# A change to a kernel

A Trainium2 kernel in Tile. Each change is traced through the code before it is run; then its result is given, and at the end why.

## The inputs

From the reference program:

~~~python
D_MODEL = 1024
BATCH = 1
SEQ = 2048
DEPTH = 1
N_META = 16
D_MIX = D_MODEL
GLA_HEADS = 4
GLA_DK = D_MIX // 4 // GLA_HEADS
GLA_DV = D_MIX // 2 // GLA_HEADS
GLA_RANK = 16
GLA_TAU = 16.0
GLA_CHUNK = 64
GLA_PAD = GLA_CHUNK - N_META
SWA_HEADS = 8
SWA_KV_HEADS = 2
SWA_GROUP = SWA_HEADS // SWA_KV_HEADS
SWA_HD = D_MIX // 2 // SWA_HEADS
SWA_WINDOW = 128
SWA_BLOCK = 128
ROPE_DIM = SWA_HD // 4
ROPE_THETA = 500000.0
D_FF = 4 * D_MODEL
EPS = 1e-5
IN_SIZES = (GLA_HEADS * GLA_DK,
            GLA_HEADS * GLA_DK,
            GLA_HEADS * GLA_DV,
            GLA_HEADS * GLA_DV,
            GLA_RANK,
            SWA_HEADS * SWA_HD,
            SWA_KV_HEADS * SWA_HD,
            SWA_KV_HEADS * SWA_HD)
D_IN = sum(IN_SIZES)
kernel_name = "hybrid_gla_swa_sink_meta_layer"
_drawn_inputs = setup_inputs
def setup_inputs(seed: int = 0) -> dict:
    key = jax.random.key(seed)
    ks = jax.random.split(key, 14)
    f32 = jnp.float32
    nrm = lambda k, shape, s: jax.random.normal(k, shape, f32) * s
    return {
        "x": nrm(ks[0], (BATCH, SEQ, D_MODEL), 1.0),
        "meta_tokens": nrm(ks[1], (N_META, D_MODEL), 1.0),
        "norm_mix_w": 1.0 + nrm(ks[2], (DEPTH, D_MODEL), 0.02),
        "w_in": nrm(ks[3], (DEPTH, D_MODEL, D_IN), D_MODEL ** -0.5),
        "w_gate_up": nrm(ks[4], (DEPTH, GLA_RANK, GLA_HEADS * GLA_DK), GLA_RANK ** -0.5),
        "b_gate": nrm(ks[5], (DEPTH, GLA_HEADS * GLA_DK), 0.1),
        "gla_norm_w": 1.0 + nrm(ks[6], (DEPTH, GLA_DV), 0.02),
        "sinks": nrm(ks[7], (DEPTH, SWA_HEADS), 1.0),
        "w_out": nrm(ks[8], (DEPTH, D_MIX, D_MODEL), D_MIX ** -0.5),
        "norm_ff_w": 1.0 + nrm(ks[9], (DEPTH, D_MODEL), 0.02),
        "w_ff1": nrm(ks[10], (DEPTH, D_MODEL, D_FF), D_MODEL ** -0.5),
        "w_ff2": nrm(ks[11], (DEPTH, D_FF, D_MODEL), D_FF ** -0.5),
        "final_norm_w": 1.0 + nrm(ks[12], (D_MODEL,), 0.02),
    }
def setup_inputs(seed=0):
    import zlib
    import numpy as np
    out = dict(_drawn_inputs(seed))
    spreads = {}
    factors = {'norm_mix_w': 3.112,
     'b_gate': 2.82,
     'gla_norm_w': 6.356,
     'sinks': 64.0,
     'norm_ff_w': 10.108,
     'final_norm_w': 8.265}
    for name, (base, spread) in spreads.items():
        noise = np.random.default_rng([zlib.crc32(name.encode()), seed]).standard_normal(out[name].shape)
        drawn = base * np.exp(spread * noise) if base else spread * noise
        out[name] = __import__('jax').numpy.asarray(drawn.astype(out[name].dtype))
    for name, factor in factors.items():
        out[name] = (out[name] * factor).astype(out[name].dtype)
    return out
~~~

## The kernel

This version passes the check below. Parts that the changes do not touch are left out, as marked.

~~~python
import contextlib
import numpy as np
import concourse.bass as bass
import concourse.tile as tile
from concourse import mybir
F32 = mybir.dt.float32
F32R = mybir.dt.float32r
U8 = mybir.dt.uint8
U32 = mybir.dt.uint32
AF = mybir.ActivationFunctionType
ALU = mybir.AluOpType
PSUM = bass.MemoryType.PSUM
DRAM = bass.MemoryType.DRAM
P = 128
D = 1024
L = 2048
KT = 8
NM = 16
NB = 512
TB = L // NB
HALF = 1024
FF = 4096
EPS = 1e-5
# ... lines 24 to 33 stand in the diff
def two(t):
    return t.rearrange("p (k c) -> p k c", k=2)
class Layer:
    def __init__(self, tc, a, out):
        self.tc, self.nc, self.a, self.out = tc, tc.nc, a, out
    def consts(self, cp):
        nc, a = self.nc, self.a
        t = cp.tile([P, 39], F32, name="vecs", tag="vecs")
        nc.sync.dma_start(out=t, in_=a["vecs"])
        self.nmix, self.nff, self.nfin = t[:, 0:8], t[:, 8:16], t[:, 16:24]
# ... lines 44 to 49 left out
    def warm_up(self, n=12):
        ps = self.px.tile([P, NB], F32, name="warm", tag="sx")
        for _ in range(n):
            self.nc.tensor.matmul(ps[:, :P], lhsT=self.ones, rhs=self.ones, start=True, stop=True)
    def more_consts(self):
# ... lines 55 to 64 left out
        nc.vector.tensor_scalar(self.nsink, self.sinks, -1.0, None, ALU.mult)
    def rsqrt(self, pool, src, n, scale, out, parts=P):
# ... lines 67 to 69 left out
        nc.scalar.activation(y, src, AF.Ln, bias=self.eps[:parts], scale=scale)
        self.exped = nc.scalar.activation(y, y, AF.Exp, scale=-0.5)
        nc.vector.scalar_tensor_tensor(t, src, EPS / scale, y, ALU.add, ALU.mult)
        nc.vector.scalar_tensor_tensor(t, t, -0.5 * scale, y, ALU.mult, ALU.mult)
        return nc.vector.scalar_tensor_tensor(out, t, 1.5, y, ALU.add, ALU.mult)
# ... lines 75 to 82 left out
    def rstd_bc(self, acc, n=NB, last=None):
        nc = self.nc
        ps = self.px.tile([P, NB], F32, name="psn", tag="sx")[:, :n]
        nc.tensor.matmul(ps, lhsT=self.ones, rhs=acc, start=True, stop=last is None)
        if last is not None:
            nc.tensor.matmul(ps, lhsT=self.ones, rhs=last, start=False, stop=True)
        return self.rsqrt_of(ps, n)
    def rsqrt_of(self, ps, n=NB):
        rb = self.np_.tile([P, NB], F32, name="rb", tag="rb", bufs=3)[:, :n]
        self.normed = self.rsqrt(self.np_, ps, n, 1.0 / D, rb), self.exped
# ... lines 93 to 102 left out
        raw = wp.tile([P, 1024], F32, name="raw", tag="raw")[:, :n]
# ... lines 104 to 118 left out
    def unit(self, name, dt=F32R, pool=None):
        pool = pool or self.ap_
        return pool.tile([P, 1024], dt, name=name, tag=pool.name)
    def pair(self, name, dt=F32R, pool=None):
        t = self.unit(name, dt, pool)
        return t[:, :NB], t[:, NB:]
    def halves(self, name, dt, keep=None):
        rest = []
        def half():
            if not rest:
                t = self.unit(name, dt)
                if keep is not None:
                    keep.append(t)
                rest.extend((t[:, :NB], t[:, NB:]))
            return rest.pop(0)
        return half
    def split_scaled(self, src, w, hl):
        nc = self.nc
        h, l = hl
        nc.scalar.activation(h, src, AF.Copy, scale=w)
        nc.vector.scalar_tensor_tensor(l, src, w, h.bitcast(F32), ALU.mult, ALU.subtract)
    def mm3(self, ps, wh, wl, ah, al, first, last, skip=False):
# ... lines 141 to 143 left out
        nc.tensor.matmul(ps, lhsT=wh, rhs=al, start=False, stop=last, skip_group_check=skip)
# ... lines 145 to 154 left out
    def meta_prep(self, cp):
# ... lines 156 to 163 left out
        for kt in range(KT):
            t = self.mp.tile([P, 48], F32R, name=f"um{kt}", tag=f"um{kt}")
            nc.vector.tensor_scalar(t, self.ones[:, :48], 0.0, None, ALU.mult)
# ... lines 167 to 170 left out
        for kt in range(KT // 2):
            t = self.mp.tile([P, 48], F32R, name=f"umd{kt}", tag=f"umd{kt}")
            nc.vector.tensor_scalar(t, self.ones[:, :48], 0.0, None, ALU.mult)
            lo, d = xm[:, KT + kt, :], xm[:, 2 * KT + kt, :]
            nc.vector.tensor_scalar(lo, xm[:, kt, :], self.nmix[:, kt : kt + 1], None, ALU.mult)
            k2 = kt + KT // 2
            nc.vector.scalar_tensor_tensor(d, xm[:, k2, :], self.nmix[:, k2 : k2 + 1], lo, ALU.mult, ALU.subtract)
# ... lines 178 to 186 left out
    def rope(self, sp, raw, out, cs, n):
# ... lines 188 to 190 left out
        nc.vector.tensor_tensor(sw, sw, cs[:, 1, :], ALU.mult)
        nc.vector.tensor_tensor(out, raw, cs[:, 0, :], ALU.mult)
        nc.vector.tensor_tensor(out, out, sw, ALU.add)
    def in_prep(self, blk, between=()):
# ... lines 195 to 197 left out
        for kt in range(0, KT, 2):
            x = self.xp.tile([P, 1024], F32, name="x", tag="x")
            nc.sync.dma_start(out=x, in_=a["x"][blk, :, kt : kt + 2, :].rearrange("p k c -> p (k c)"))
            for k in range(2):
# ... lines 202 to 204 left out
                self.sumsq_add(xk, acc, kt + k, fast=blk > 0 or kt + k > 5)
# ... lines 206 to 209 left out
    def meta_features(self, f, w, sp):
# ... lines 211 to 219 left out
        nc.vector.tensor_tensor(dst, dst, self.rbm, ALU.mult)
        if f == F_SK:
            self.rope(sp, dst, dst, self.csm, NM)
    def evac(self, blk, f, ps, rb, cs, sp):
        nc = self.nc
        st = sp.tile([P, NB], F32, name="st", tag="st", bufs=3)
        if f <= F_SQ:
            self.rope(sp, ps, st, cs, NB)
        elif F_Q <= f < F_K:
            nc.vector.scalar_tensor_tensor(st, ps, 0.125, rb, ALU.mult, ALU.mult)
        else:
            nc.vector.tensor_tensor(st, ps, rb, ALU.mult)
        if F_SQ <= f < F_Q:
            dst = self.feat[blk].rearrange("(h g d) f c -> h g d f c", h=2, g=4)[:, f - F_SQ, :, F_SQ:F_Q, :]
            for h in range(2):
                nc.sync.dma_start(out=dst[h].rearrange("d t c -> t d c"), in_=st[64 * h : 64 * h + 64])
        else:
            nc.sync.dma_start(out=self.feat[blk, :, f, :], in_=st)
    def load_cs(self, kind, blk, rb, sp):
        t = sp.tile([P, 2, NB], F32, name="cs", tag="cs", bufs=2)
        self.nc.sync.dma_start(out=t, in_=self.a["cs"][kind, blk])
        self.nc.vector.tensor_tensor(t, t, rb.unsqueeze(1).to_broadcast([P, 2, NB]), ALU.mult)
# ... lines 242 to 251 left out
    def first_proj(self, sp, wp, pp):
# ... lines 253 to 255 left out
        pss = [[pool.tile([P, NB], F32, name="psd", tag=tag) for _ in feats] for pool, tag in ((self.pd, "d"), (pp, "e"))]
# ... lines 257 to 264 left out
            t = wp.tile([P, 768], F32, name="raw", tag="w0", bufs=4)
# ... lines 266 to 289 left out
        raw = {}
# ... lines 291 to 319 left out
        def rest(nxt):
            next(nxt)
            rb.append(self.rstd_bc(accs[1]))
            self.after = self.normed
# ... lines 324 to 331 left out
            for _ in nxt:
                pass
            return rt
        return u, rb, rest
    def in_proj(self, hf, sp, pools=None):
# ... lines 337 to 365 left out
        def values(ch):
# ... lines 367 to 369 left out
            for j0 in range(0, 8, 2):
                pss = [self.pd.tile([P, NB], F32, name="psd", tag="d")[:, :VH] for _ in range(2)]
# ... lines 372 to 383 left out
                    st = sp.tile([P, NB], F32, name="st", tag="st", bufs=3)[:, :VH]
# ... lines 385 to 389 left out
        first, last = range(F_Q, F_Q + 3), range(NFEAT - 3, NFEAT)
        if pools:
            u, rb, rest = self.first_proj(sp, *pools)
# ... lines 393 to 431 left out
        else:
            last = [10, 11]
# ... lines 434 to 440 left out
    def quarters(self, u, rt, sp, cover):
# ... lines 442 to 451 left out
        def scale(t, name, k0):
            for k in range(2):
                c = t[name][:, k * NB : (k + 1) * NB]
                nc.scalar.activation(c, c, AF.Copy, scale=self.nmix[:, k0 + k : k0 + k + 1])
# ... lines 456 to 474 left out
        def rest(n, name):
# ... lines 476 to 488 left out
        for _ in cover:
# ... lines 490 to 513 left out
    def value_quarters(self, q, ws, ops, rt, sp, later):
# ... lines 515 to 580 left out
            st = sp.tile([P, NB], F32, name="st", tag="st", bufs=3)[:, :VH]
# ... lines 582 to 587 left out
        at = 2
# ... lines 589 to 597 left out
        one, two, three = {}, {}, {}
# ... lines 599 to 783 left out
    def swa_load(self, b, sp):
        nc = self.nc
        blk, j = b // 4, b % 4
# ... lines 787 to 821 left out
        for _ in range(START):
# ... lines 823 to 878 left out
        st = sp.tile([P, 8, 4], F32, name="sst", tag="sst", bufs=2)
# ... lines 880 to 956 left out
        nc.scalar.activation(out, out, AF.Exp, scale=-1.0)
# ... lines 958 to 989 left out
    def block_decays(self, e):
        nc = self.nc
        at, n = 0, 512
        factor = {}
        s = 1
        while s <= 64:
            factor[s] = e[:, at : at + n]
            pairs = e[:, at : at + n].rearrange("p (n two) -> p n two", two=2)
# ... lines 998 to 1001 left out
        nc.scalar.activation(e[:, : at + n], e[:, : at + n], AF.Exp, scale=1.0 / 16.0)
        return factor
    def decayed_keys(self, gp, B, k, n):
        nc = self.nc
        kt = gp.tile([P, 2, P], F32, name="kt", tag="r", bufs=1)[:, :, :n]
        nc.vector.tensor_tensor(kt, B[:, :, n - 1 : n].to_broadcast([P, 2, n]), B, ALU.subtract)
        nc.scalar.activation(kt, kt, AF.Exp, scale=1.0 / 16.0)
        nc.vector.tensor_tensor(kt, kt, k, ALU.mult)
# ... lines 1010 to 1031 left out
    def gla(self, gp):
# ... lines 1033 to 1041 left out
        front, last = self.gla_front(gp, self.gla_gates(0, gp)), L // 256 - 1
# ... lines 1043 to 1058 left out
        for _ in gates:
            pass
        B = g[:, 1]
        for hp in range(2):
            nc.vector.tensor_tensor_scan(B[:, hp, :], self.ones[:, :NM], g[:, 0, hp, :], 0.0, ALU.mult, ALU.add)
# ... lines 1064 to 1079 left out
        for c in range(last + 1):
            if c < last:
# ... lines 1082 to 1084 left out
            outs = yield from self.gla_pair(c, gp, now, outs, state if c == 0 else iter(()), c < last)
            now = self.next
        for _ in outs:
# ... lines 1088 to 1096 left out
    def gla_front(self, gp, lr):
# ... lines 1098 to 1102 left out
        for _ in gates:
            pass
# ... lines 1105 to 1109 left out
    def gla_level(self, s, qpad, k, AT, factor):
# ... lines 1111 to 1113 left out
        for j in range(2):
            for hp in range(2):
                ql = qpad[:, :, hp, j * P : (j + 1) * P].rearrange("p h (n two s) -> p h n two s", two=2, s=s)
# ... lines 1117 to 1121 left out
        f = factor[s].rearrange("p (n two) -> p n two", two=2)
        kv = k.rearrange("p a (n two s) -> p (a n) two s", two=2, s=s)[:, :, 0, :]
        nc.vector.tensor_tensor(kv, kv, f[:, :, 1:2].to_broadcast([P, n, s]), ALU.mult)
        qv = qpad.rearrange("p h a (n two s) -> p h (a n) two s", two=2, s=s)[:, :, :, 1, :]
        nc.vector.tensor_tensor(qv, qv, f[:, :, 0:1].unsqueeze(1).to_broadcast([P, 2, n, s]), ALU.mult)
# ... lines 1127 to 1133 left out
        av = AT.rearrange("p h (n two s) -> p h n two s", two=2, s=s)
        mk = self.lmask[:, li, :].rearrange("p (n s) -> p n s", s=s)
        nc.vector.copy_predicated(
            av[:, :, :, 1, :], mk.unsqueeze(1).to_broadcast([P, 8, 64 // s, s]),
            ps.rearrange("p (h n s) -> p h n s", h=8, s=s),
        )
    def gla_pair(self, c, gp, now, outs, state, more):
# ... lines 1141 to 1152 left out
        nc.vector.tensor_tensor(qkp, q, k, ALU.mult)
        nc.vector.tensor_tensor(q, q, factor[1].rearrange("p (a n) -> p a n", a=2), ALU.mult)
# ... lines 1155 to 1168 left out
        for h in range(4):
            nc.scalar.activation(AT[:, h, :], self.ident, AF.Copy, scale=dg[:, h : h + 1])
        yield
        next(outs, None)
        for h in range(4, 8):
            nc.scalar.activation(AT[:, h, :], self.ident, AF.Copy, scale=dg[:, h : h + 1])
# ... lines 1175 to 1209 left out
    def gla_out(self, b, gp, AT, qB, kT, v, eB):
# ... lines 1211 to 1218 left out
        st = gp.tile([P, 2, 4], F32, name="gst", tag="gst")
# ... lines 1220 to 1223 left out
        nc.vector.tensor_scalar(vv, st[:, 0, :], 1.0 / P, EPS, ALU.mult, ALU.add)
        nc.scalar.activation(y, vv, AF.Ln)
        nc.scalar.activation(y, y, AF.Exp, scale=-0.5)
        nc.vector.tensor_tensor(t, y, y, ALU.mult)
        nc.vector.scalar_tensor_tensor(t, t, -0.5, vv, ALU.mult, ALU.mult)
        nc.vector.scalar_tensor_tensor(st[:, 1, :], t, 1.5, y, ALU.add, ALU.mult)
        nc.vector.tensor_tensor(
            o, po.rearrange("p (h c) -> p h c", h=4), st[:, 1, :].unsqueeze(2).to_broadcast([P, 4, P]), ALU.mult
# ... lines 1232 to 1234 left out
        for hp in range(2):
            scaled = nc.scalar.activation(self.S[:, hp, :], self.S[:, hp, :], AF.Copy, scale=eB[:, hp, :])
# ... lines 1237 to 1247 left out
        with self.tc.issue_after(scaled.ins), self.tc.issue_after(added.ins):
            self.log_sigmoid(rf, sg)
            nc.scalar.activation(sg, sg, AF.Exp)
            nc.vector.tensor_tensor(sg, sg, rf, ALU.mult)
# ... lines 1252 to 1255 left out
        nc.vector.scalar_tensor_tensor(sg, pt, self.gn, sg, ALU.mult, ALU.mult)
        nc.sync.dma_start(out=self.mix[b // 4, :, 0:4, cols], in_=sg.rearrange("p (a b) -> p a b", a=4))
        self.done_g = b + 1
    def load_mix(self, blks, mx, pool=None):
        nc = self.nc
        for i, blk in enumerate(blks):
            self.need_mix(4 * blk + 4)
            mx.append([])
            for kt in range(0, KT, 2):
                t = self.wp.tile([P, 1024], F32, name="mx", tag="raw")
                nc.sync.dma_start(out=t, in_=self.mix[blk, :, kt : kt + 2, :].rearrange("p k c -> p (k c)"))
                yield
                for k in range(2):
# ... lines 1269 to 1272 left out
                    mx[i].append((h, l))
                yield
    def start_mix(self, blks, pool=None):
        mx = []
        return self.load_mix(blks, mx, pool), mx
    def out_proj(self, blk, mx, halloc, acc, after=None, ws=()):
        nc, a = self.nc, self.a
        hs = []
        for m in range(KT):
            w = ws[m] if m < len(ws) else self.split_w(a["wo"][m].rearrange("p k c -> p (k c)"), key=("wo", m))
            h = halloc()
            nc.sync.dma_start(out=h, in_=a["x"][blk, :, m, :])
            ps = yield from self.product(w, lambda k: mx[k])
# ... lines 1286 to 1294 left out
    def trunk(self, blk, ahead_of, hid_unit, last):
        nc, a = self.nc, self.a
        ahead, mx = self.ahead or self.start_mix([blk])
        for _ in ahead:
            pass
        self.ahead = None
        acc = self.acc_tile()
        units = []
        def keep(m, h):
            nc.sync.dma_start(out=self.hmid[blk, :, m, :], in_=h)
        hs = yield from self.out_proj(blk, mx[0], self.halves("h", F32, units), acc, keep)
        f = []
        for m in range(KT):
            f.append(self.pair("f"))
# ... lines 1309 to 1314 stand in the diff
            if not rb:
                rb.append(self.rstd_bc(acc))
                self.rms.append(rb[0])
            r = self.np_.tile([P, NB], F32, name="fr", tag="sq", bufs=3)
            nc.vector.scalar_tensor_tensor(r, ps, 0.0, rb[0], ALU.max, ALU.mult)
            nc.scalar.activation(r, r, AF.Square)
            t = hid_unit(ff)
            h, l = t[:, :NB], t[:, NB:]
            nc.scalar.activation(h, r, AF.Copy)
            nc.vector.tensor_tensor(l, r, h.bitcast(F32), ALU.subtract)
            if last and ff in groups[0]:
                nc.sync.dma_start(out=self.held[ff], in_=t.bitcast(F32))
            else:
# ... lines 1328 to 1335 stand in the diff
            for m in range(KT):
                w = self.split_w(lambda t: self.w2_load(t, group, m), len(group) * P, ("w2", g, m))
# ... lines 1338 to 1349 stand in the diff
                            next(self.ahead[0], None)
                if last:
                    next(self.prefetch, None)
                yield
        groups = GROUPS
        done = 0
        for g, group in enumerate(groups):
            until = group[-1] + 2 if g < len(groups) - 1 else group[-1] + 1
# ... lines 1358 to 1360 left out
            if g or not last:
                yield from down(g)
    def outputs(self, blk, tiles):
# ... lines 1364 to 1371 left out
        for m in range(KT + 1):
            if m < KT:
                h = tiles[m]
                nc.vector.scalar_tensor_tensor(h, h, self.nfin[:, m : m + 1], rf, ALU.mult, ALU.mult)
            if m:
                nc.sync.dma_start(out=self.out[blk, :, m - 1, :], in_=tiles[m - 1])
# ... lines 1378 to 1383 left out
        nc.scalar.activation(wh, src, AF.Copy)
        return (wh, wl), lambda: nc.vector.tensor_tensor(wl, src, wh.bitcast(F32), ALU.subtract)
    def w2_load(self, t, group, m):
        at = 0
        while at < len(group):
            k = group[at] % 8
            n = min(8 - k, len(group) - at)
# ... lines 1391 to 1396 stand in the diff
            self.nc.sync.dma_start(out=u.bitcast(F32), in_=self.held[len(hid)])
            hid.append((u[:, :NB], u[:, NB:]))
    def stage(self, blks, ax, hb, pq, spots):
        nc = self.nc
        ops = {n: [] for n in range(1, 8)}
        hu = [[], []]
        st = dict(blks=blks, ax=ax, hb=hb, pq=pq, ops=ops, hu=hu, rb=[])
        def op_hi(n, src):
            h, l = self.unit("oh", F32R, spots[n].pop(0)), self.unit("ol", F32R, spots[n].pop(0))
            nc.scalar.activation(h, src, AF.Copy)
            for c in (slice(0, NB), slice(NB, 1024)):
                ops[n].append((h[:, c], l[:, c]))
            return lambda: nc.vector.tensor_tensor(l, src, h.bitcast(F32), ALU.subtract)
        def normed(t, j):
            nc.vector.tensor_tensor(two(t), two(t), st["rb"][j].unsqueeze(1).to_broadcast([P, 2, NB]), ALU.mult)
        st.update(op_hi=op_hi, normed=normed)
# ... lines 1413 to 1473 stand in the diff
        st["hs"] = [st["units"][m // 2][:, (m % 2) * NB : (m % 2 + 1) * NB] for m in range(KT)]
        with self.tc.manual_schedule():
            self.ordered(st)
    def cov_load(self, st, m):
        raw = st.setdefault("cov_raw", {})[m] = self.wp.tile([P, 1024], F32, name="raw", tag="raw")
        if st["tail"]:
            self.w2_load(raw, GROUPS[0], m)
        else:
            self.nc.sync.dma_start(out=raw, in_=self.a["wo"][m].rearrange("p k c -> p (k c)"))
# ... lines 1483 to 1488 left out
    def cov_split(self, st, m):
        nc = self.nc
        wh = self.wp.tile([P, 1024], F32R, name="wh", tag="wh")
        wl = st.get("cov_wl", {}).pop(m, None) or self.cov_low(st, m)
        st["cov_wl"].pop(m, None)
        raw = st["cov_raw"].pop(m)
# ... lines 1495 to 1498 left out
    def tail_pair(self, blks, ax, hb, pq):
        nc, a = self.nc, self.a
        spots = {1: [ax] * 4, 2: [ax] * 4, 6: [ax] * 4, 5: [ax] * 3 + [None], 7: [hb] * 4, 4: [hb] + [None] * 3, 3: [None] * 4}
        st = self.stage(blks, ax, hb, pq, spots)
        st.update(tail=True, t1=[ax, ax], hs=self.left[0], rb=[self.rb2], hid=[])
        ahead, mx = self.ahead
        self.ahead = None
        acc = st["acc"] = self.acc_tile()
        hu, normed, op_hi = st["hu"], st["normed"], st["op_hi"]
        for u in range(4):
            t = self.unit("hu", F32)
            nc.sync.dma_start(out=two(t), in_=self.hres[0, :, 2 * u : 2 * u + 2, :])
            hu[0].append(t)
        def scale(m, h):
            nc.scalar.activation(h, h, AF.Copy, scale=self.nff[:, m : m + 1])
# ... lines 1514 to 1516 left out
        def after(m, h):
            done.append((m, h))
            if m:
                store(*done[m - 1])
                scale(*done[m - 1])
            for _ in range((2, 2, 0, 2, 1, 1, 1, 1)[m]):
                next(self.finish, None)
            if m in (2, 3):
                for k in range(4 * m - 8, 4 * m - 4):
                    scale(k, hu[0][k // 2][:, (k % 2) * NB : (k % 2 + 1) * NB])
            if m in (4, 5):
                normed(hu[0][2 * m - 8], 0)
                normed(hu[0][2 * m - 7], 0)
            if m in (6, 7):
                op_hi(m - 5, hu[0][2 * m - 12])()
                op_hi(m - 5, hu[0][2 * m - 11])()
            if m == 3:
                self.held_units(st["hid"], [hb] * 5)
            if m == 7:
                self.cov_load(st, 0)
                self.cov_load(st, 1)
                self.held_units(st["hid"], [None] * 3)
                store(m, h)
                scale(m, h)
        for _ in ahead:
            pass
        yield from self.out_proj(blks[1], mx[0], self.halves("h", F32, hu[1]), acc, after, self.left[1])
        for _ in self.finish:
            pass
# ... lines 1546 to 1548 left out
    def ordered(self, st):
        nc, a = self.nc, self.a
        tail, blks, ax, hb, pq = (st[n] for n in ("tail", "blks", "ax", "hb", "pq"))
        hu, rb, ops, op_hi, normed = (st[n] for n in ("hu", "rb", "ops", "op_hi", "normed"))
        hs1, hid3, w_hi = st["hs"], st["hid"], self.w_hi
        nj, j0, full = (16, 0, 14) if tail else (JOINT // 2, PLAIN // 2, JOINT // 2)
# ... lines 1555 to 1559 left out
            return self.wp.tile([P, 1024], F32, name=name, tag="raw")
# ... lines 1561 to 1592 left out
        b11, b21, b12, b22 = hu[0][:2], hu[0][2:], hu[1][:2], hu[1][2:]
        t1 = [None, None]
        def sum_1(u):
            t1[u] = self.unit("t1", F32, st["t1"][u])
# ... lines 1597 to 1643 left out
        if tail:
            chain[:0] = [
                (3.0, 0, lambda: rb.append(self.rsqrt_of(psn))),
                (1.23, 0, lambda: normed(b12[0], 1)),
                (1.23, 0, lambda: normed(b12[1], 1)),
                (1.23, 0, lambda: normed(b22[0], 1)),
                (1.23, 0, lambda: normed(b22[1], 1)),
            ]
        budget = 0.0
        def work(us):
            nonlocal budget
            budget += us
            while chain and budget >= chain[0][0] and (len(chain[0]) < 4 or now >= chain[0][3]):
                cost, _, fn = chain.pop(0)[:3]
# ... lines 1658 to 1663 left out
        def cov_add(m, ps):
# ... lines 1665 to 1670 left out
            if m % 2:
                nc.sync.dma_start(out=self.hres[0, :, m - 1 : m + 1, :], in_=two(st["units"][m // 2]))
        for i in range(16):
            m, half = i // 2, i % 2
            now = i
            if i % 2 == 0:
                if i // 2 + 1 < 8:
                    self.cov_split(st, i // 2 + 1)
                if i // 2 + 2 < 8 and i // 2 + 2 not in st["cov_raw"]:
                    self.cov_load(st, i // 2 + 2)
# ... lines 1681 to 1701 left out
        def f_load(u):
            t = f_state[u] = self.unit("h1", F32)
            nc.sync.dma_start(out=two(t), in_=self.hone[u])
# ... lines 1705 to 1711 left out
        def f_scale(u, i):
            h = f_state[u][:, i * NB : (i + 1) * NB]
            m = 2 * u + i
            nc.vector.scalar_tensor_tensor(h, h, self.nfin[:, m : m + 1], f_state["rf"], ALU.mult, ALU.mult)
            if i:
                nc.sync.dma_start(out=self.out[1, :, m - 1 : m + 1, :], in_=two(f_state[u]))
# ... lines 1718 to 1720 left out
        for of in (f_square, f_scale) if tail else ():
# ... lines 1722 to 1750 left out
            TT(o["t5"], o["c00"], o["u2"], ALU.subtract)
            TT(o["t3"], o["c11"], o["u2"], ALU.subtract)
        def close_2(o):
            TT(o["u2"], o["c11"], o["t5"], ALU.add)
            o["t4"], _ = self.pair("t4", F32)
            TT(o["t4"], o["s"], o["u2"], ALU.subtract)
        if tail:
            W2 = Second(self, ax, hb, pq, ((0, 1, 2, 3), (4, 5, 6)), 0, 0, hops, (self.hres[0], self.hres[1]))
# ... lines 1759 to 1765 stand in the diff
            o = {"j": j, "b0": bank(0), "b1": bank(1)}
            nxt = j < nj - 1
            mids = old is not None and old["j"] < full
            for slot, (n, b) in enumerate(((1, "b0"), (6, "b1"), (2, "b0"), (5, "b2"), (7, "b1"), (4, "b3"), (3, "b2"))):
                if n in (5, 4):
                    o[b] = bank(n == 4)
                todo = plan[min(j, 1)][slot] if nxt else ""
                for i in range(2):
# ... lines 1774 to 1841 left out
                if j >= 2 and slot in (3, 6, 0) and later:
                    later.pop(0)()
# ... lines 1844 to 1848 left out
        while later:
            later.pop(0)()
# ... lines 1851 to 1854 left out
        hs, units, hid, ws, rest = W2.run()
        if not tail:
            for fn in rest:
                fn()
            self.finish = self.outputs(blks[0], hs[0])
            self.left = hs[1], W2.wo
            return
        for _ in self.last_down(blks, hs, units, hid, ws, rest, pq):
            pass
    def last_down(self, blks, hs, units, hid, ws, rest, pq):
        nc = self.nc
        pools = ((self.pd, "d"), (pq, "q"))
        def final(nb, c, acc, sq=None):
# ... lines 1868 to 1870 left out
            for m in (0, 1, 4, 5):
                h = units[nb][m % 2][m // 4].rearrange("p (two c) -> p two c", two=2)[:, :, c]
                o = self.unit("o", F32).rearrange("p (k c) -> p k c", k=1024 // n)[:, :2, :]
                nc.vector.tensor_tensor(o, h, rf.unsqueeze(1).to_broadcast([P, 2, n]), ALU.mult)
                nc.sync.dma_start(out=self.out[blks[nb], :, m : m + 3 : 2, c], in_=o)
                yield
        todo, late = iter(()), None
        for nb, c in [(0, slice(0, NB)), (1, slice(0, 256)), (1, slice(256, NB))]:
# ... lines 1879 to 1881 left out
            def weigh(m):
                h = hs[nb][m][:, c]
                nc.scalar.activation(h, h, AF.Copy, scale=self.nfin[:, m : m + 1])
            for m in range(KT):
                ps = yield from self.product(ws[m], lambda k: tuple(t[:, c] for t in hid[k][nb]), 4, 0, n, pools[m % 2])
                while rest and nb == 0:
                    rest.pop(0)()
# ... lines 1889 to 1909 left out
            for _ in todo:
                pass
# ... lines 1912 to 1916 left out
        for _ in todo:
            pass
    def drive(self, dense, until=lambda: False):
        for _ in dense:
# ... lines 1921 to 1928 left out
        while min(self.done_s, self.done_g) < n:
            self.mix_stage()
    def run(self):
        tc, nc = self.tc, self.nc
        nc.scalar.preload_act_table_set("natural_log_exp_and_others")
        self.have_v = self.have_s = self.have_r = 0
        self.done_s = self.done_g = 0
# ... lines 1936 to 1942 stand in the diff
            tc.tile_pool(name="scratch", bufs=1, space=DRAM) as dr,
            tc.tile_pool(name="const", bufs=1) as cp,
            tc.tile_pool(name="norm", bufs=1) as self.np_,
            tc.tile_pool(name="wts", bufs=3) as self.wp,
            tc.tile_pool(name="acts", bufs=16) as self.ap_,
            contextlib.ExitStack() as rest,
            tc.tile_pool(name="pd", bufs=3, space=PSUM) as self.pd,
            tc.tile_pool(name="px", bufs=2, space=PSUM) as self.px,
        ):
            self.feat = dr.tile([TB, P, NFEAT, NB], F32, name="feat", tag="feat")
            self.vals = dr.tile([L // P, P, VC], F32, name="vals", tag="vals")
            self.mix = dr.tile([TB, P, KT, NB], F32, name="mix", tag="mix")
            self.hres = dr.tile([2, P, KT, NB], F32, name="hres", tag="hres")
            self.hops = dr.tile([7, 7, P, 2, NB], F32, name="hops", tag="hops")
            self.hops_j = dr.tile([JOINT // 4, 7, P, 2, NB], F32, name="hops_j", tag="hops_j")
            self.hmid = dr.tile([2, P, KT, NB], F32, name="hmid", tag="hmid")
            self.hpart = dr.tile([2, P, KT, NB], F32, name="hpart", tag="hpart")
            self.lows = dr.tile([4 + KT + PLAIN + KT * len(GROUPS), P, 1024], F32, name="lows", tag="lows")
            self.held = dr.tile([8, P, 1024], F32, name="held", tag="held")
# ... lines 1962 to 1966 left out
            sa = left.enter_context(tc.tile_pool(name="sa", bufs=1, side="right"))
            metas = contextlib.ExitStack()
            self.mp = metas.enter_context(tc.tile_pool(name="mp", bufs=1, side="right"))
            with (
                tc.tile_pool(name="w0", bufs=1) as w0,
                tc.tile_pool(name="pe", bufs=3, space=PSUM) as pe,
# ... lines 1973 to 1975 left out
            with (
                tc.tile_pool(name="tw", bufs=16) as self.tw,
                tc.tile_pool(name="vw", bufs=1) as self.vw,
                tc.tile_pool(name="pe", bufs=3, space=PSUM) as self.pe,
# ... lines 1980 to 1982 left out
            self.xp = left.enter_context(tc.tile_pool(name="xp", bufs=3, side="right"))
            with (
                tc.tile_pool(name="pm", bufs=1, space=PSUM) as self.pm,
                tc.tile_pool(name="mixc", bufs=1) as mc,
                tc.tile_pool(name="swa", bufs=1) as sp,
                tc.tile_pool(name="gla", bufs=1) as gp,
            ):
                self.swa_setup(mc)
                self.gla_setup(mc)
                self.streams = [self.gla(gp), self.swa(sp)]
                next(self.streams[0])
                with left:
                    for dense, alone in ((first, 0), (self.in_proj(1, sa), 2)):
                        for _ in range(alone):
                            next(dense)
# ... lines 1998 to 2007 stand in the diff
                tc.tile_pool(name="ax", bufs=16) as ax,
                tc.tile_pool(name="pq", bufs=3, space=PSUM) as pq,
            ):
                st = self.joint_pair([0, 1], ax, hb, pq)
                self.drive(last)
                self.joint_run(st)
                self.drive(self.tail_pair([2, 3], ax, hb, pq))
class Second:
# ... lines 2016 to 2025 left out
    def __init__(self, lay, ax, hb, pq, groups, flip, k0, hops, srcs):
        self.lay, self.nc, self.a, self.ax, self.hb, self.pq = lay, lay.nc, lay.a, ax, hb, pq
# ... lines 2028 to 2031 left out
        for pairs in groups:
            n = len(pairs)
            for p, (op, quad, cont, name, alu) in enumerate(self.ORDER):
                for q, kp in enumerate(pairs):
                    self.steps.append(
                        dict(bank=flip ^ (p & 1), op=op, quad=quad, cont=cont, name=name, alu=alu, kp=kp,
                             first=q == 0, last=q == n - 1)
# ... lines 2039 to 2057 left out
        self.job(n + 1 + late, self.load_acc, "x", 0, 1, hb)
# ... lines 2059 to 2065 left out
        self.hid, self.ws, self.raw = [None] * 4, [None] * 8, {}
    def add_last(self):
        for k, at in enumerate((34, 36, 39, 40)):
            self.job(at - 4, self.load_hid, k)
            self.job(at, self.split_hid, k)
        for mp, at in enumerate((42, 44, 45, 47)):
            self.job(at - 5, self.load_w, mp)
            self.job(at, self.split_ws, mp)
    def add_mix(self, st):
        lay, end = self.lay, len(self.steps)
        lay.ahead = lay.start_mix([3], self.ax)
# ... lines 2077 to 2094 left out
    def load_r(self, kp, quad):
        t = self.R[kp, quad] = self.lay.unit("rw", F32, self.ax)
        k = 2 * (self.k0 + kp)
        src = self.a["w2q"][k : k + 2, :, quad * NB : (quad + 1) * NB]
        self.nc.sync.dma_start(out=two(t), in_=src.rearrange("k p c -> p k c"))
    def load_b(self, s):
        st = self.steps[s]
        t = self.B[s] = self.lay.unit("b", F32)
        self.nc.sync.dma_start(out=two(t), in_=self.hops[st["kp"], st["op"]])
    def load_acc(self, name, j, odd, pool=None):
        self.acc[name] = []
        for u in range(2):
            t = self.lay.unit("acc", F32, pool)
            src = self.srcs[j].rearrange("p (q two) c -> p two q c", two=2)[:, odd, 2 * u : 2 * u + 2, :]
            self.nc.sync.dma_start(out=two(t), in_=src)
            self.acc[name].append(t)
    def load_hid(self, k):
        t = self.raw["h", k] = self.lay.unit("b", F32)
        self.nc.sync.dma_start(out=two(t), in_=self.lay.hlast[k])
    def load_w(self, mp):
        t = self.raw["w", mp] = self.lay.wp.tile([P, 1024], F32, name="raw", tag="raw")
        self.nc.sync.dma_start(out=two(t), in_=self.a["w2"][3, 2 * mp : 2 * mp + 2, :, 4:8].rearrange("m p k c -> p m (k c)"))
    def split(self, src):
        nc = self.nc
        h, l = self.lay.unit("h", F32R, self.ax), self.lay.unit("l", F32R, self.ax)
# ... lines 2120 to 2122 left out
    def split_hid(self, k):
        self.hid[k] = self.split(self.raw["h", k])
# ... lines 2125 to 2139 left out
    def prepare_hi(self, s):
        st = self.steps[s]
        self.w[s], w_lo = self.w_hi(self.R[st["kp"], st["quad"]])
        h, l = self.lay.unit("bh", F32R, self.hb), self.lay.unit("bl", F32R)
# ... lines 2144 to 2146 left out
    def prepare_lo(self, s):
        w_lo, h, l = self.low.pop(s)
# ... lines 2149 to 2161 left out
    def do(self, at):
        for fn in self.jobs.pop(at, ()):
            fn()
    def run(self):
# ... lines 2166 to 2173 left out
        for s, st in enumerate(self.steps):
            i = st["bank"]
            if st["first"] and not st["cont"]:
                pool, tag = pools[i]
                banks[i] = [pool.tile([P, NB], F32, name="psw", tag=tag) for _ in range(3)]
                banks[i].insert(2, lay.px.tile([P, NB], F32, name="psw", tag="sx"))
            wh, wl = self.w[s]
            for half in range(2):
                for m in range(4):
                    c = slice(half * NB + m * P, half * NB + (m + 1) * P)
                    start = st["first"] and not st["cont"] and half == 0
                    lay.mm3(banks[i][m], wh[:, c], wl[:, c], *self.b[s][half], start, st["last"] and half == 1, True)
            if read:
                evict(*read)
            read = (st, banks[i]) if st["last"] else None
            self.do(s)
        acc = self.acc
        tiles = {n: [acc[n][m // 2][:, (m % 2) * NB : (m % 2 + 1) * NB] for m in range(4)] for n in ("c11", "c21", "e", "f")}
        hs = [[None] * KT for _ in range(2)]
# ... lines 2193 to 2195 left out
        rest = [lambda: evict(*read)]
        for u in range(2):
            rest.append(lambda u=u: nc.vector.tensor_tensor(acc["e"][u], acc["e"][u], acc["c21"][u], ALU.add))
            rest.append(lambda u=u: nc.vector.tensor_tensor(acc["f"][u], acc["e"][u], acc["f"][u], ALU.subtract))
        return hs, ((acc["c11"], acc["c21"]), (acc["f"], acc["e"])), self.hid, self.ws, rest
# ... lines 2201 to 2209 left out
def layout(inp):
# ... lines 2211 to 2246 left out
    for n, s in enumerate(LEVELS):
        for c in range(64):
            blk = c // s
            lm[:, n, c] = (jj // (2 * s) == blk) & (jj % (2 * s) < s)
# ... lines 2251 to 2270 left out
~~~

## The check

Each version is built for the chip and then run in the instruction-level simulator with its race detector on. The run must end, and the outputs must be finite and agree with the reference within bounds. A version can fail by a data race, a semaphore race, a deadlock, NaN or inf, wrong values, a read of memory that it has not written, or a refusal by the build. The simulator fills memory that was never written with NaN and refuses most reads of bytes that still belong to an earlier tile. Tile gives a tile its slot at its first write; tiles of one tag take their slots in the order in which the code first writes them, while other ready work may be reordered; a deadlock over slots is found when the kernel is built. The race detector takes semaphore waits and drains, with what follows from them, as order. Queue order serves between TensorE's matmuls and transposes, except in the row-tile case below; on another engine it does not order a compute instruction's write after an earlier compute instruction's read, whatever the distance. It also counts as data races, when nothing orders them, two engines on one PSUM bank and 32-partition quadrant, reads included; two matmuls from different row tiles of one tiling mode into one bank and quadrant; and two Pool instructions in which different Q7 cores both read or both write the same 16 partitions, the cores being counted from each operand's start partition. A wait on an engine's compute instruction covers its earlier compute instructions. Most reads of SBUF or PSUM bytes last written under another tensor's name are refused, padding included.

## Change 1, to the kernel above

~~~diff
--- before.py
+++ after.py
@@ -24,10 +24,10 @@
 VC = 656
 VH = 328
 LEVELS = (64, 32, 16, 8, 4, 2, 1)
-JOINT = 20
+JOINT = 24
 PLAIN = 32 - JOINT
 GROUPS = [list(range(0, 8))] + ([list(range(8, PLAIN))] if PLAIN > 8 else [])
-HALF_WAY = PLAIN - 6
+HALF_WAY = 3
 F_SK, F_SQ, F_Q, F_K, F_R = 0, 1, 5, 7, 9
 NFEAT = 13
 START, PACE = 9, 9
@@ -1309,6 +1309,7 @@
             self.split_scaled(hs[m], self.nff[:, m : m + 1], f[m])
         rb = []
         hid = {}
+        early = self.early_steps = self.early()
         def up(ff):
             w = self.split_w(a["w1"][ff].rearrange("p k c -> p (k c)"), key=("w1", ff))
             ps = yield from self.product(w, lambda k: f[k])
@@ -1328,8 +1329,12 @@
                 hid[ff] = h, l
             if last:
                 self.half_way = ff >= HALF_WAY
-                if ff > HALF_WAY:
-                    next(self.prefetch, None)
+                if ff <= HALF_WAY:
+                    next(early, None)
+                    next(early, None)
+                else:
+                    for _ in range(3):
+                        next(self.prefetch, None)
             yield
         def down(g):
             group = groups[g]
@@ -1338,12 +1343,8 @@
                 ps = yield from self.product(w, lambda k: hid[group[k]], len(group))
                 nc.vector.tensor_tensor(hs[m], hs[m], ps, ALU.add)
                 if g == len(groups) - 1:
-                    if m % 2 == 0 and self.stores:
-                        self.stores.pop(0)()
                     if m % 2:
-                        self.stores.append(lambda m=m: nc.sync.dma_start(out=self.hpart[blk, :, m - 1 : m + 1, :], in_=two(units[m // 2])))
-                        if not last:
-                            self.stores.pop(0)()
+                        nc.sync.dma_start(out=self.hpart[blk, :, m - 1 : m + 1, :], in_=two(units[m // 2]))
                     if not last and m >= 2:
                         self.ahead = self.ahead or ahead_of()
                         for _ in range(2 if len(group) < 8 else 3):
@@ -1391,6 +1392,22 @@
             src = self.a["w2"][group[at] // 8, m, :, k : k + n, :].rearrange("p k c -> p (k c)")
             self.nc.sync.dma_start(out=t[:, at * P : (at + n) * P], in_=src)
             at += n
+    def early(self):
+        nc = self.nc
+        self.hu0, (self.mix2, self.mx2) = [], self.start_mix([2], lambda k: self.hb if k < 5 else self.ap_)
+        for u in range(4):
+            t = self.unit("hu", F32)
+            nc.sync.dma_start(out=two(t), in_=self.hmid[0, :, 2 * u : 2 * u + 2, :])
+            self.hu0.append(t)
+        yield
+        for u in range(4):
+            next(self.mix2)
+            yield
+            for m in (2 * u, 2 * u + 1):
+                h = self.hu0[u][:, (m % 2) * NB : (m % 2 + 1) * NB]
+                nc.scalar.activation(h, h, AF.Copy, scale=self.nff[:, m : m + 1])
+            nc.vector.tensor_tensor(two(self.hu0[u]), two(self.hu0[u]), self.rms[0].unsqueeze(1).to_broadcast([P, 2, NB]), ALU.mult)
+            yield
     def held_units(self, hid, pools):
         for pool in pools:
             u = self.unit("hid", F32R, pool)
@@ -1413,61 +1430,61 @@
         return st
     def joint_pair(self, blks, ax, hb, pq):
         nc, a = self.nc, self.a
-        spots = {1: [ax] * 4, 2: [ax] * 4, 6: [None] * 4, 5: [None] * 4, 7: [hb] * 4, 4: [hb, ax, None, None], 3: [ax] * 4}
+        spots = {1: [ax] * 4, 2: [ax] * 4, 6: [ax] * 4, 5: [None] * 4, 7: [hb] * 4, 4: [hb, ax, None, None], 3: [ax] + [None] * 3}
         st = self.stage(blks, ax, hb, pq, spots)
         st.update(tail=False, rb=self.rms, t1=[None, None])
-        mix, mx = self.start_mix([2], lambda k: hb if k < 5 else self.ap_)
-        st["mx"] = mx
+        for _ in self.early_steps:
+            pass
+        st["mx"], mix = self.mx2, self.mix2
         hu = st["hu"]
-        def load(j):
+        hu[0] += self.hu0
+        self.hu0 = None
+        def load():
             for u in range(4):
                 t = self.unit("hu", F32, ax)
-                nc.sync.dma_start(out=two(t), in_=self.hmid[blks[j], :, 2 * u : 2 * u + 2, :])
-                hu[j].append(t)
-        def scale(j, u):
-            for m in (2 * u, 2 * u + 1, 2 * u + 2, 2 * u + 3):
-                h = hu[j][m // 2][:, (m % 2) * NB : (m % 2 + 1) * NB]
+                nc.sync.dma_start(out=two(t), in_=self.hmid[blks[1], :, 2 * u : 2 * u + 2, :])
+                hu[1].append(t)
+        def scale(u):
+            for m in range(2 * u, 2 * u + 4):
+                h = hu[1][m // 2][:, (m % 2) * NB : (m % 2 + 1) * NB]
                 nc.scalar.activation(h, h, AF.Copy, scale=self.nff[:, m : m + 1])
-        def norm(j, u):
-            st["normed"](hu[j][u], j)
-            st["normed"](hu[j][u + 1], j)
+        def norm(u):
+            st["normed"](hu[1][u], 1)
+            st["normed"](hu[1][u + 1], 1)
         def op(n, u):
             st["op_hi"](n, hu[0][u])()
             st["op_hi"](n, hu[0][u + 1])()
         def prefetch():
-            load(0)
-            scale(0, 0)
-            yield
-            load(1)
-            norm(0, 0)
-            scale(0, 2)
-            yield
+            load()
             op(1, 0)
-            scale(1, 0)
-            norm(0, 2)
-            yield
-            scale(1, 2)
-            norm(1, 0)
+            yield
+            next(mix, None)
+            scale(0)
+            yield
+            next(mix, None)
+            norm(0)
+            yield
+            next(mix, None)
+            scale(2)
+            yield
+            next(mix, None)
+            norm(2)
+            yield
             op(2, 2)
-            yield
-            norm(1, 2)
             yield
             for _ in mix:
                 yield
-            for m in range(3):
-                self.cov_load(st, m)
-            yield
         self.prefetch = prefetch()
         return st
     def joint_run(self, st):
         nc = self.nc
         for _ in self.prefetch:
             pass
+        for m in range(3):
+            self.cov_load(st, m)
         self.cov_split(st, 0)
         st["hid"], st["units"], st["acc"] = st["mx"][0], [], self.acc_tile()
         for u in range(4):
-            if u == 3:
-                self.stores.pop(0)()
             t = self.unit("h", F32)
             nc.sync.dma_start(out=two(t), in_=self.a["x"][2, :, 2 * u : 2 * u + 2, :])
             st["units"].append(t)
@@ -1759,7 +1776,7 @@
             W2.add_last()
         else:
             pairs = tuple(range(nj // 2))
-            part = self.hpart if PLAIN > 8 else (self.hpart[0], self.hmid[1])
+            part = self.hpart[0], self.hmid[1]
             W2 = Second(self, ax, hb, pq, (pairs[:3], pairs[3:]), 1, PLAIN // 2, hops, (part[0], part[1]))
             W2.add_mix(st)
         for j in range(nj):
@@ -1936,7 +1953,7 @@
         self.ahead = None
         self.finish = None
         self.left = None
-        self.rms, self.stores = [], []
+        self.rms = []
         self.low_at = {}
         self.half_way = False
         with (
@@ -1998,10 +2015,10 @@
                         self.drive(dense)
                 pad = rest.enter_context(tc.tile_pool(name="pad", bufs=1, side="right"))
                 nc.gpsimd.memset(pad.tile([P, 56], F32, name="pad", tag="pad"), 0.0)
-                hb = rest.enter_context(tc.tile_pool(name="hb", bufs=5, side="right"))
+                hb = self.hb = rest.enter_context(tc.tile_pool(name="hb", bufs=5, side="right"))
                 hid_unit = lambda ff: self.unit("hid", F32R, hb if ff % 9 < 5 else self.ap_)
                 self.drive(self.trunk(0, lambda: self.start_mix([1]), hid_unit, False))
-                last = self.trunk(1, None, lambda ff: self.unit("hid", F32R, hb if ff < 5 else self.ap_), True)
+                last = self.trunk(1, None, lambda ff: self.unit("hid", F32R), True)
                 self.drive(last, lambda: self.half_way)
                 self.need_mix(16)
             with (
~~~

### Trace

1. Hunks in order.
 - Constants: JOINT 24, so PLAIN = 8, GROUPS = [0..7] alone, HALF_WAY = 3.
 - `trunk`: a generator `early` is made, stepped twice per `up` for ff 0..3; `prefetch` is stepped three times for ff 4..7.
 - `down`: the `hpart` store is issued at once, the `stores` list goes.
 - New `early`: four "hu" units in pool acts, the mix of block 2 into hb/acts, then scale and norm.
 - `joint_pair`: operand spots move (6 to ax, three of 3 to acts); hu[0] now comes from acts; `prefetch` is rewritten.
 - `joint_run`: three `cov_load` calls after the prefetch; the last `stores` pop goes.
 - `ordered`: part = (hpart[0], hmid[1]).
 - `run`: `self.stores` goes, `self.hb` is set, hid of trunk 1 comes from acts.

2. Sizes from PLAIN = 8. `lows` has 4 + 8 + 8 + 8 = 28 rows: eight w1, eight wo, eight w2 of the one group, and four more. `hops_j` has 24 // 4 = 6 rows. In `ordered`, nj = 12, j0 = 4, full = 12, pairs = 0..5 as (0,1,2) and (3,4,5). So the six hop rows match six pairs.

3. Does `load_r` leave w2q? It reads k = 2 * (self.k0 + kp). With k0 passed as PLAIN // 2, the raw numbers are 8..18 here and 12..20 in the passing version. The assignment of `self.k0` and the layout of w2q are left out. The new k range ends no later than the old under a literal reading. If the constructor halves k0, the ranges are 4..15 and 6..15, both ending at 16 entries. No overrun can be shown.

4. Which partial sums reach the joint output? trunk(0) runs up 0..7 and `down(0)`, where g == len(groups) - 1 = 0, so `hpart[0]` is stored for m = 1, 3, 5, 7: all four units. trunk(1) has g = 0 and last true, so `if g or not last` skips `down`; hpart[1] is never written. The new line `part = self.hpart[0], self.hmid[1]` reads hmid[1], which `keep` writes for all eight m. Group 0 of block 1 is stored by `self.held[ff]` for ff 0..7 and read by `held_units` 5 + 3 = 8 in the tail, whose `cov_load` uses GROUPS[0]. Every ff is thus added once: 0..7 in the tail cover, 8..31 in the joint part. This closes both the NaN and the wrong-value question here.

5. The removed `stores`. Formerly trunk(1) left one closure for `joint_run`. Now the printed uses are all gone together, and the immediate DMA reads units[m // 2] after both halves were added, since it stands under `if m % 2`. The DMA follows the vector add through Tile's tracking of the tile.

6. Step count of `early`. Yields: 1 + 4 * 2 = 9. ff 0..3 take eight: the hu loads; then mix, scale for u = 0, 1, 2; then mix for u = 3. `half_way` is set at ff = 3, so `drive` stops after those steps. `for _ in self.early_steps` in `joint_pair` runs the scale and norm of u = 3. It happens before `hu[0] += self.hu0`, so all four units are finished. trunk(0) also makes a generator, but never steps it, because the stepping stands under `if last`; `early_steps` is replaced when trunk(1) reaches its own line.

7. Step count of the mix. `load_mix` yields twice per kt, 8 in all. `early` takes four (kt = 0 and 2, loaded and split). `prefetch` takes four more (kt = 4 and 6), then `for _ in mix` ends it. With three steps per `up`, ff 4..7 give 12 steps for some seven resumptions, and `joint_run` drains any remainder. mx[0] has eight pairs when `st["hid"]` takes it. `need_mix(12)` is called from inside the dense generator, as `need_mix(8)` is by `ahead` in trunk(0); a stream is not re-entered, since early belongs to the dense side.

8. Is self.rms[0] alive and written? trunk(0)'s first `up` appends it; "rb" has three buffers, trunk(1) takes a second. hmid[0] was written by trunk(0). Scale by nff then multiplication by rms[0] is the same arithmetic as the removed scale(0, u) and norm(0, u).

9. Slots of acts in trunk(1). f holds 8. The four h units are read by `split_scaled` and the hmid DMA, and nothing later, as `down` is skipped; they free before or while hu loads. After that: f 8 + hu 4 + hid 1 = 13 for ff 0..3. From kt = 4 the mix adds k = 5, 6, 7: 8 + 4 + 3 = 15, leaving one slot for hid. Each hid frees when its `held` store ends, which depends on nothing allocated later. Tight, but no cycle. hb: hid of trunk(1) no longer uses it, so the five mix units follow trunk(0)'s hid, last read in `down(0)`.

10. Slots of wp "raw", three. One mix load stays open across one `up`, and is consumed at the next early or prefetch step; the `up` weight takes another. The three `cov_load` calls come after the dense drain, with all mix raws split. `cov_split(0)` then finds raw 0 and loads continue at i // 2 + 2 = 2, already present, then 3.

11. Slots of ax: hu[1] 4 + op1 4 + op2 4 = 12 in the prefetch, and op6's 4 fill 16. The remaining two (op4's second, op3's first) need hu[1] units to free. The final set is 4 + 4 + 4 + 1 + 1 = 14, against 15 in the tail's list.

12. Slots of acts in the cover: mix 3 + h 4 + hu0 4 + t1 2 = 13. Question: do op5's four fit? That makes 17, unless one of these units frees in time. After the cover the resident operands are 5: 4, 4: 2, 3: 3 = 9, against 10 before (6: 4, 5: 4, 4: 2). hb's op7 and op4 need five slots after the mix, as before. The bodies of the chain (1597-1643) are left out, so the exact order of frees stays unseen.

13. The jobs of W2: steps grow from 35 to 42, the tail runs 49; `add_mix` counts from len(steps). nj stays even and flip stays 1. The `bank` function is left out.

14. Races: new instructions are tile copies, vector multiplies and DMAs on tracked tiles; no PSUM operand, no Pool compute, no hand-made semaphore. `activation` Copy and `tensor_tensor` on SBUF fp32 are legal.

15. Weighing: nothing printed breaks. The riskiest new access is the W2 read of hmid[1] in place of hpart[1], closed by `part = self.hpart[0], self.hmid[1]` with `keep`. The residual risk is a slot deadlock in acts or ax through unseen chain lines. A pass is forecast.

Verdict before the run: it passes the check (chance of passing: 77 in 100).

### Result

The version passed the check.

## Why change 1 passed

A near version deadlocked:

~~~text
DeadlockException: Deadlock detected!
Tile raw_9194 (needed by I-9195, InstDMACopy from kernel.py::107) is waiting for a slot of tag 'raw' (without tag= or offset=, a tile's tag is its name) of pool 'wts' (bufs=3); all of that tag's slots are held by raw_9188, raw_9190, raw_9192.
If the tiles on a line above must be live at the same time, raise bufs= for their tag or give some of them another tag.
  line 2281, in kernel: with tile.TileContext(nc) as tc:
~~~

From that version to this one:

~~~diff
--- before.py
+++ after.py
@@ -1310,5 +1310,5 @@
         rb = []
         hid = {}
-        early = self.early()
+        early = self.early_steps = self.early()
         def up(ff):
             w = self.split_w(a["w1"][ff].rearrange("p k c -> p (k c)"), key=("w1", ff))
@@ -1434,4 +1434,6 @@
         st = self.stage(blks, ax, hb, pq, spots)
         st.update(tail=False, rb=self.rms, t1=[None, None])
+        for _ in self.early_steps:
+            pass
         st["mx"], mix = self.mx2, self.mix2
         hu = st["hu"]
@@ -1473,7 +1475,4 @@
             for _ in mix:
                 yield
-            for m in range(3):
-                self.cov_load(st, m)
-            yield
         self.prefetch = prefetch()
         return st
@@ -1482,4 +1481,6 @@
         for _ in self.prefetch:
             pass
+        for m in range(3):
+            self.cov_load(st, m)
         self.cov_split(st, 0)
         st["hid"], st["units"], st["acc"] = st["mx"][0], [], self.acc_tile()
~~~

The place most likely to break was tag "raw" of pool "wts", `bufs=3`. `cov_load` takes one slot per call, held until `cov_split` pops it, and for these loads `cov_split` runs only from `joint_run`, after `self.drive(last)`. Each `up` needs a slot through `split_w`.

In the near version the three `cov_load` calls ended `prefetch`. That generator yields six times before them: early's four steps plus prefetch's four use all eight yields of the mix, so `for _ in mix` gives none. The seventh resumption makes the loads. With `for _ in range(3)`, ff = 4 and 5 use six, so it falls at ff = 6, and the `up` of ff = 7 finds no free slot.

The message fits: raw_9188, raw_9190 and raw_9192 hold every slot, and raw_9194 is the very next tile. It names no function, so the waiter is likely that weight load.

Here the loads stand in `joint_run` after `for _ in self.prefetch: pass`, with no later `up` before the splits. In the kernel before the change, ff 7..11 gave five steps and the eight turns of `down(1)` gave eight more, against thirteen earlier yields (five of its own and eight of the mix), so the loads also waited for that drain.

The rule comes from the code and the message: a tag has `bufs` slots, and once all are held, a holder must be freed by code that does not itself wait behind the next request.

On a chip. No chip run of this version is shown, and a pass in the simulator leaves that open.

The trace in hindsight. The forecast was right. Step 10 decided it: the `cov_load` calls "come after the dense drain, with all mix raws split". Step 7's "12 steps for some seven resumptions" is the count that makes the old placement fatal, though the trace did not join the two.

One false detail in step 10: an open mix load is "consumed at the next early or prefetch step". In `early` the load is call 2 and the split call 4, with a scale and norm between; only in `prefetch` are they consecutive.

Step 13's 35, 42 and 49 rest on `ORDER`, left out. Step 12's frees rest on the left-out chain, and step 9's three mix units on left-out lines. The pass settles the doubts over slots in acts and ax, and over w2q's range.

To carry over. When a generator that takes pool slots is stepped more often inside a loop using the same tag, count its yields against the steps and find which iteration reaches the slot-holding loads. If their release comes only after the loop, in code that itself waits behind the loop's next request, and they hold every slot that the loop still needs, put the loads after it too, or give the tag more `bufs`, or some of the tiles another tag.
